# Start of the projection phase: norm gain spread by a matmul, three transpose bank pairs, first low-part weights on GpSimd, and a new order of early work on every engine

A Trainium2 kernel in raw Bass, reviewed for correctness before it was run.

## The reference

~~~python
import math
import jax, jax.numpy as jnp
from jax import lax
import numpy as np
D_MODEL = 1024
BATCH = 1
SEQ = 1024
DEPTH = 1
CHUNK = 64
N_META = 16
D_MIX = D_MODEL
D_A = D_MIX // 2
HEAD_A = 64
H_A = D_A // HEAD_A
LORA_W = 64
LORA_A = 64
LORA_G = 128
DECAY_SCALE = math.exp(-0.5)
GN_EPS_A = 64e-5
D_B = D_MIX - D_A
H_B = 4
HEAD_B = D_B // H_B
ROPE_BASE = 10000.0
GN_EPS_B = 1e-5
P_A = 3 * D_A + LORA_W + LORA_A + LORA_G
P_B = 4 * D_B
P_IN = P_A + P_B
N_GROUPS = 4
EXPERTS_PER_GROUP = 8
N_EXPERTS = N_GROUPS * EXPERTS_PER_GROUP
TOP_K = 2
D_EXPERT = 512
MOE_BLOCK = 128
NORM_EPS = 1e-6
kernel_name = 'hybrid_rwkv7_retention_hmoe'
def rmsnorm(x, g):
    xf = x.astype(jnp.float32)
    y = xf * lax.rsqrt(jnp.mean(xf * xf, axis=-1, keepdims=True) + NORM_EPS)
    return (y * g.astype(jnp.float32)).astype(x.dtype)
def head_norm(y, eps):
    mean = jnp.mean(y, axis=-1, keepdims=True)
    var = jnp.mean(jnp.square(y - mean), axis=-1, keepdims=True)
    return (y - mean) * lax.rsqrt(var + eps)
def rwkv7_mix(z, mu, decay_w0, decay_up, iclr_a0, iclr_up, gate_up, k_k, k_a, r_k, ln_w, ln_b):
    zf = z.astype(jnp.float32)
    z_prev = jnp.pad(zf, ((0, 0), (1, 0), (0, 0)))[:, :-1]
    zs = zf + (z_prev - zf) * mu
    offs = [D_A, 2 * D_A, 3 * D_A, 3 * D_A + LORA_W, 3 * D_A + LORA_W + LORA_A]
    r, k, v, w_lo, a_lo, g_lo = jnp.split(zs, offs, axis=-1)
    log_w = -DECAY_SCALE * jax.nn.sigmoid(decay_w0 + jnp.tanh(w_lo) @ decay_up)
    a = jax.nn.sigmoid(iclr_a0 + a_lo @ iclr_up)
    g = jax.nn.sigmoid(g_lo) @ gate_up
    B_, L_, _ = r.shape
    hs = lambda t: t.reshape(B_, L_, H_A, HEAD_A)
    r, k, v, a, log_w = hs(r), hs(k), hs(v), hs(a), hs(log_w)
    kk = k * k_k.reshape(H_A, HEAD_A)
    kk = kk / jnp.maximum(jnp.sqrt(jnp.sum(kk * kk, axis=-1, keepdims=True)), 1e-12)
    k = k * (1.0 + (a - 1.0) * k_a.reshape(H_A, HEAD_A))
    w = jnp.exp(log_w)
    def step(S, inp):
        r_t, w_t, k_t, v_t, kk_t, b_t = inp
        S = (S * w_t[:, :, None, :]
             + jnp.einsum('bhvk,bhk->bhv', S, -kk_t)[..., None] * b_t[:, :, None, :]
             + v_t[..., None] * k_t[:, :, None, :])
        return S, jnp.einsum('bhvk,bhk->bhv', S, r_t)
    xs = tuple(jnp.moveaxis(t, 1, 0) for t in (r, w, k, v, kk, kk * a))
    S0 = jnp.zeros((B_, H_A, HEAD_A, HEAD_A), jnp.float32)
    _, y = lax.scan(step, S0, xs)
    y = jnp.moveaxis(y, 0, 1)
    y = head_norm(y, GN_EPS_A).reshape(B_, L_, D_A) * ln_w + ln_b
    bonus = jnp.sum(r * k * r_k.reshape(H_A, HEAD_A), axis=-1, keepdims=True) * v
    return (y + bonus.reshape(B_, L_, D_A)) * g
def retention_mix(z, gn_w):
    zf = z.astype(jnp.float32)
    q, k, v, g = jnp.split(zf, 4, axis=-1)
    B_, L_, _ = q.shape
    q = q.reshape(B_, L_, H_B, HEAD_B)
    k = k.reshape(B_, L_, H_B, HEAD_B)
    v = v.reshape(B_, L_, H_B, HEAD_B)
    pos = jnp.arange(L_, dtype=jnp.float32)
    inv_freq = ROPE_BASE ** (-jnp.arange(0, HEAD_B, 2, dtype=jnp.float32) / HEAD_B)
    ang = pos[:, None] * inv_freq[None, :]
    cos = jnp.cos(ang)[None, :, None, :]
    sin = jnp.sin(ang)[None, :, None, :]
    def rope(t):
        t1, t2 = jnp.split(t, 2, axis=-1)
        return jnp.concatenate([t1 * cos - t2 * sin, t1 * sin + t2 * cos], axis=-1)
    q = rope(q)
    k = rope(k) * (HEAD_B ** -0.5)
    pad = (-L_) % CHUNK
    n_chunks = (L_ + pad) // CHUNK
    def chunked(t):
        t = jnp.pad(t, ((0, 0), (pad, 0), (0, 0), (0, 0)))
        return t.reshape(B_, n_chunks, CHUNK, H_B, HEAD_B).transpose(1, 0, 3, 2, 4)
    qc, kc, vc = chunked(q), chunked(k), chunked(v)
    log_gamma = jnp.log1p(-jnp.exp2(-5.0 - jnp.arange(H_B, dtype=jnp.float32)))
    idx = jnp.arange(CHUNK)
    rel = idx[:, None] - idx[None, :]
    decay_in = jnp.where(rel >= 0, jnp.exp(log_gamma[:, None, None] * jnp.maximum(rel, 0).astype(jnp.float32)), 0.0)
    q_decay = jnp.exp(log_gamma[:, None] * (idx + 1).astype(jnp.float32))
    k_decay = jnp.exp(log_gamma[:, None] * (CHUNK - 1 - idx).astype(jnp.float32))
    chunk_decay = jnp.exp(log_gamma * CHUNK)
    scores = jnp.einsum('nbhcd,nbhmd->nbhcm', qc, kc) * decay_in
    inner = jnp.einsum('nbhcm,nbhme->nbhce', scores, vc)
    def step(R, inp):
        q_c, k_c, v_c = inp
        cross = jnp.einsum('bhcd,bhde->bhce', q_c, R) * q_decay[None, :, :, None]
        R = R * chunk_decay[None, :, None, None] + jnp.einsum('bhmd,bhme->bhde', k_c * k_decay[None, :, :, None], v_c)
        return R, cross
    R0 = jnp.zeros((B_, H_B, HEAD_B, HEAD_B), jnp.float32)
    _, cross = lax.scan(step, R0, (qc, kc, vc))
    y = (inner + cross).transpose(1, 0, 3, 2, 4).reshape(B_, n_chunks * CHUNK, H_B, HEAD_B)[:, pad:]
    y = head_norm(y, GN_EPS_B).reshape(B_, L_, D_B) * gn_w
    return y * jax.nn.silu(g)
def hier_moe(u, w_rg, b_rg, w_re, b_re, w_gate, w_up, w_down):
    B_, L_, D_ = u.shape
    T = B_ * L_
    uf = u.reshape(T, D_)
    group_prob = jax.nn.softmax((uf @ w_rg).astype(jnp.float32) + b_rg.astype(jnp.float32), axis=-1)
    g_p, g_idx = lax.top_k(group_prob, 1)
    exp_logits = ((uf @ w_re).astype(jnp.float32) + b_re.astype(jnp.float32)).reshape(T, N_GROUPS, EXPERTS_PER_GROUP)
    exp_logits = exp_logits[jnp.arange(T), g_idx[:, 0]]
    e_p, e_idx = lax.top_k(jax.nn.softmax(exp_logits, axis=-1), TOP_K)
    weight = g_p * e_p / jnp.sum(e_p, axis=-1, keepdims=True)
    expert = g_idx * EXPERTS_PER_GROUP + e_idx
    n_assign = T * TOP_K
    e_flat = expert.reshape(-1).astype(jnp.int32)
    w_flat = weight.reshape(-1)
    tok_flat = jnp.repeat(jnp.arange(T, dtype=jnp.int32), TOP_K)
    order = jnp.argsort(e_flat)
    e_s, w_s, tok_s = e_flat[order], w_flat[order], tok_flat[order]
    counts = jnp.zeros((N_EXPERTS,), jnp.int32).at[e_flat].add(1)
    padded = (counts + MOE_BLOCK - 1) // MOE_BLOCK * MOE_BLOCK
    pad_end = jnp.cumsum(padded)
    pad_start = pad_end - padded
    raw_start = jnp.cumsum(counts) - counts
    dest = pad_start[e_s] + jnp.arange(n_assign, dtype=jnp.int32) - raw_start[e_s]
    n_blocks = -(-(n_assign + N_EXPERTS * (MOE_BLOCK - 1)) // MOE_BLOCK)
    n_rows = n_blocks * MOE_BLOCK
    row_tok = jnp.zeros((n_rows,), jnp.int32).at[dest].set(tok_s)
    row_w = jnp.zeros((n_rows,), jnp.float32).at[dest].set(w_s)
    block_expert = jnp.minimum(jnp.searchsorted(pad_end, jnp.arange(n_blocks, dtype=jnp.int32) * MOE_BLOCK, side='right'), N_EXPERTS - 1)
    x_rows = uf[row_tok].reshape(n_blocks, MOE_BLOCK, D_)
    def run_block(args):
        xb, e = args
        hid = jax.nn.silu(xb @ w_gate[e]) * (xb @ w_up[e])
        return hid @ w_down[e]
    y_rows = lax.map(run_block, (x_rows, block_expert)).reshape(n_rows, D_)
    out = jnp.zeros((T, D_), u.dtype).at[row_tok].add(y_rows * row_w[:, None].astype(u.dtype))
    return out.reshape(B_, L_, D_)
def setup_inputs(seed: int = 0) -> dict:
    key = jax.random.key(seed)
    ks = iter(jax.random.split(key, 32))
    f32 = jnp.float32
    nrm = lambda shape, scale: jax.random.normal(next(ks), shape, f32) * scale
    D = D_MODEL
    return {
        'x': nrm((BATCH, SEQ, D), 1.0),
        'meta_tokens': nrm((N_META, D), 1.0),
        'norm_mix': 1.0 + nrm((DEPTH, D), 0.02),
        'w_in': nrm((DEPTH, D, P_IN), D ** -0.5),
        'shift_mu': jax.random.uniform(next(ks), (DEPTH, P_A), f32, 0.1, 0.9),
        'decay_w0': jax.random.uniform(next(ks), (DEPTH, D_A), f32, -3.0, 3.0),
        'decay_up': nrm((DEPTH, LORA_W, D_A), 0.5 * LORA_W ** -0.5),
        'iclr_a0': nrm((DEPTH, D_A), 0.5),
        'iclr_up': nrm((DEPTH, LORA_A, D_A), 0.5 * LORA_A ** -0.5),
        'gate_up': nrm((DEPTH, LORA_G, D_A), LORA_G ** -0.5),
        'k_k': 0.85 + nrm((DEPTH, D_A), 0.05),
        'k_a': 1.0 + nrm((DEPTH, D_A), 0.05),
        'r_k': nrm((DEPTH, D_A), 0.1),
        'ln_w_a': 1.0 + nrm((DEPTH, D_A), 0.02),
        'ln_b_a': nrm((DEPTH, D_A), 0.02),
        'gn_w_b': 1.0 + nrm((DEPTH, D_B), 0.02),
        'w_out': nrm((DEPTH, D_MIX, D), D_MIX ** -0.5),
        'norm_ffn': 1.0 + nrm((DEPTH, D), 0.02),
        'router_group_w': nrm((DEPTH, D, N_GROUPS), D ** -0.5),
        'router_group_b': nrm((DEPTH, N_GROUPS), 0.01),
        'router_expert_w': nrm((DEPTH, D, N_EXPERTS), D ** -0.5),
        'router_expert_b': nrm((DEPTH, N_EXPERTS), 0.01),
        'moe_w_gate': nrm((DEPTH, N_EXPERTS, D, D_EXPERT), D ** -0.5),
        'moe_w_up': nrm((DEPTH, N_EXPERTS, D, D_EXPERT), D ** -0.5),
        'moe_w_down': nrm((DEPTH, N_EXPERTS, D_EXPERT, D), D_EXPERT ** -0.5),
        'norm_final': 1.0 + nrm((D,), 0.02),
    }
def reference(x, meta_tokens, norm_mix, w_in, shift_mu, decay_w0, decay_up, iclr_a0, iclr_up, gate_up,
              k_k, k_a, r_k, ln_w_a, ln_b_a, gn_w_b, w_out, norm_ffn, router_group_w, router_group_b,
              router_expert_w, router_expert_b, moe_w_gate, moe_w_up, moe_w_down, norm_final):
    B_ = x.shape[0]
    meta = jnp.broadcast_to(meta_tokens[None].astype(x.dtype), (B_, N_META, x.shape[-1]))
    h = jnp.concatenate([meta, x], axis=1)
    for i in range(DEPTH):
        u = rmsnorm(h, norm_mix[i])
        z = u @ w_in[i]
        y_a = rwkv7_mix(z[..., :P_A], shift_mu[i], decay_w0[i], decay_up[i], iclr_a0[i], iclr_up[i], gate_up[i],
                        k_k[i], k_a[i], r_k[i], ln_w_a[i], ln_b_a[i])
        y_b = retention_mix(z[..., P_A:], gn_w_b[i])
        mixed = jnp.concatenate([y_a, y_b], axis=-1).astype(h.dtype)
        h = h + mixed @ w_out[i]
        u = rmsnorm(h, norm_ffn[i])
        h = h + hier_moe(u, router_group_w[i], router_group_b[i], router_expert_w[i], router_expert_b[i],
                         moe_w_gate[i], moe_w_up[i], moe_w_down[i])
    return rmsnorm(h, norm_final)[:, N_META:]
_drawn_inputs = setup_inputs
def setup_inputs(seed=0):
    import zlib
    import numpy as np
    out = dict(_drawn_inputs(seed))
    spreads = {}
    factors = {'k_k': 12.132,
     'ln_w_a': 11.381,
     'ln_b_a': 12.337,
     'gn_w_b': 9.553,
     'router_group_b': 19.445,
     'router_expert_b': 21.707,
     'norm_final': 7.85,
     'norm_ffn': 3.857}
    for name, (base, spread) in spreads.items():
        noise = np.random.default_rng([zlib.crc32(name.encode()), seed]).standard_normal(out[name].shape)
        drawn = base * np.exp(spread * noise) if base else spread * noise
        out[name] = __import__('jax').numpy.asarray(drawn.astype(out[name].dtype))
    for name, factor in factors.items():
        out[name] = (out[name] * factor).astype(out[name].dtype)
    return out
~~~

## The kernel before

This version passed the check below.

Parts that the change does not touch are left out, as marked.

~~~python
from contextlib import ExitStack
import math
import numpy as np
import concourse.bass as bass
from concourse import mybir
F32, F32R, I32 = mybir.dt.float32, mybir.dt.float32r, mybir.dt.int32
ACT = mybir.ActivationFunctionType
ALU = mybir.AluOpType
X = mybir.AxisListType.X
P = 128
D = 1024
KD = D // P
SEQ = 1024
N_META = 16
NT = SEQ // P + 1
NTX = SEQ // P
TOK = N_META + SEQ
ROWS = NT * P
C = 64
DA, HA, HEAD_A = 512, 8, 64
DB, HB, HEAD_B = 512, 4, 128
PA, PB = 3 * DA + 256, 4 * DB
PIN = PA + PB
N_GROUPS, PER_GROUP, NE = 4, 8, 32
NR = N_GROUPS + NE
DE = 512
KE = DE // P
DECAY = math.exp(-0.5)
EXTRA = (2 * SEQ - 1) // P
NBLK = NE + EXTRA
SUB = 16
BLOCKS = [("w", 0), ("g", 0)] + [(kind, q) for q in range(4) for kind in "krv"]
BLOCKS += [(kind, p) for qk in "qk" for p in range(2) for kind in (f"{qk}a", f"{qk}b")]
BLOCKS += [("rg", i) for i in range(4)] + [("rv", i) for i in range(4)]
NB = len(BLOCKS)
EXPERT_AT = np.arange(NE).reshape(N_GROUPS, PER_GROUP).T.reshape(-1)
EARLY = NE - N_GROUPS
SHIFTED = 14
RANGES = ((0, 352), (352, 696), (696, TOK))
UNITS = [(n, r) for r in range(3) for n in range(2)] + [(n, r) for n in range(2, NB) for r in range(3)]
UNIT_NO = {u: i for i, u in enumerate(UNITS)}
Z_BANKS = 3
FM_ROWS = ("decay_w0", "iclr_a0", "k_k", "k_a", "r_k", "gn_w_b")
FM_NAMES = ("a", "b", "k", "r", "q", "kr")
TM_NAMES = ("v", "a", "bh", "kh", "kd", "rv", "rg", "gate", "bonus")
FM_ALL = 4 * len(FM_NAMES) + 4
RB_ROW, QM_ROW = TM_NAMES.index("gate"), TM_NAMES.index("gate") + 1
TM_META = ("v", "bh", "kh", "kd", "rv")
CROSSED = ("v", "bh", "kh")
# ... lines 50 to 57 left out
M_ROWS = {"ld_t": 1, "ld": 2, "ak_t": 3, "inv_1": 4, "inv_2": 5, "inv_3": 6, "inv_4": 7, "inv": 8}
M_PRODUCTS = {"g": 1, "memory": 2, "q": 3, "l2": 4, "l4": 5, "l8": 6, "inv4": 7, "inv8": 8, "w": 9, "state": 10}
M_COPIES = {"memory": 1, "q": 2, "l2": 4, "l4": 6, "l8": 7, "w": 8, "state": 9}
CONST_PARTS = [
# ... lines 62 to 66 left out
ROUTE_PARTS = [
# ... lines 68 to 76 left out
CONST_AT, NCONST = places(CONST_PARTS)
ROUTE_AT, NROUTE = places(ROUTE_PARTS)
# ... lines 79 to 135 left out
FILL = fills()
META_TURNS = [(name, q) for q in range(4) for name in ("bh", "kh", "v")]
META_TURNS += [("kd", p, a) for p in range(2) for a in range(2)] + [("rv", i) for i in range(4)]
META_NO = {name: i for i, name in enumerate(META_TURNS)}
KEPT = ("consts_loaded", "x_rows_loaded0", "x_rows_loaded1", "w_gate_loaded1", "w_down_loaded0", "w_up_loaded1",
        "tm_rv_stored", "inv_stored", "meta_stored0", "meta_stored1", "meta_stored2", "x_turned", "x_hi_ready", "x_lo_ready", "gate_hi_ready", "up_hi_ready",
        "gate_lo_ready", "gate_done", "up_lo_ready")
MATRIX = 4 * KD * DE
def layer(nc, d, out):
    with ExitStack() as top:
        sems = {}
        def sem(name):
            if name not in sems:
                sems[name] = nc.alloc_semaphore(name=name)
# ... lines 150 to 156 left out
        def tile(stack, name, shape, dt=F32):
            return stack.enter_context(nc.sbuf_tensor(name, shape, dt))
        scr = lambda name, shape, dt=F32: nc.dram_tensor(name, shape, dt, kind="Internal").ap()
# ... lines 160 to 167 left out
        ps = top.enter_context(nc.psum_tensor("ps", [P, 8, 512], F32))
# ... lines 169 to 207 left out
ZEROS_FROM = 4
SOLVE_US = {("v", 3): 9.0, ("bonus", 3): 4.0, 16: 1.5}
# ... lines 210 to 223 left out
SOLVE = solve_steps()
SOLVE_EARLY = SOLVE["bonus", 3].stop - 1
FIRST_ROWS = 16
# ... lines 227 to 230 left out
def project(nc, d, env):
# ... lines 232 to 234 left out
    with ExitStack() as s:
# ... lines 236 to 290 left out
        sum_at, coef_at, rn_meta_at, meta_at = 0, 64, 96, lambda i: P + P * (i % 3)
        def z_of(n, r_):
            c0, c1 = RANGES[r_]
            return ps[:, UNIT_NO[n, r_] % Z_BANKS, 0:c1 - c0]
        def z_after(n):
            return UNIT_NO[n, 2] + 1
        N_SH = 3 * SHIFTED
        RG_FREE = (("tm_gate_stored", 64), ("tm_bonus_stored", 64), ("tm_rg_stored0", 16), ("tm_rg_stored1", 16))
# ... lines 299 to 306 left out
        def meta_rows(name, i):
            at = TM_META.index(name) * DA + i * P
            return tm_meta_dram[:, at:at + P]
        def kd_rows(p):
            at = TM_NAMES.index("kd") * DA + p * 2 * HEAD_B
            return tm_dram[:, at:at + 2 * HEAD_B].rearrange("(t p) (h c) -> p t h c", p=P, c=HEAD_B)
        def kd_meta_rows(p, a):
            at = TM_META.index("kd") * DA + p * 2 * HEAD_B
            return tm_meta_dram[:, at:at + 2 * HEAD_B].rearrange("m (h a c) -> m a h c", a=2, c=C)[:, a]
        with nc.Block() as block:
            @block.sync
            def _(sp):
                def load_w(n):
                    if n >= 3:
                        sp.wait_ge(sem("z_ready"), z_after(n - 3))
                    sp.dma_start(w_raw[n % 3][:], d["w_in"][n]).then_inc(sem(f"w_loaded{n % 3}"), 16)
                def load_x(t):
                    sp.dma_start(h_in[t], x[(t - 1) * P:t * P, :]).then_inc(sem(f"h_loaded{t}"), 16)
                def param(dst, src):
# ... lines 326 to 337 left out
                def store_meta(name):
                    i = META_NO[name]
                    sp.wait_ge(sem("meta_taken"), i + 1)
                    dst = kd_meta_rows(*name[1:]) if name[0] == "kd" else meta_rows(*name)
                    src = m_stage[0:N_META, i % 3, :]
                    if name[0] == "kd":
                        src = src.rearrange("m (h c) -> m h c", c=C)
                    sp.dma_start(dst, src).then_inc(sem(f"meta_stored{i % 3}"), 16)
                sp.dma_start(h_in[0][0:N_META, :], d["meta_tokens"]).then_inc(sem("h_loaded0"), 16)
                load_x(1)
                sp.dma_start(gain, d["norm_mix"].partition_broadcast(P)).then_inc(sem("gain_loaded"), 16)
                sp.dma_start(ident, d["consts"][:, 0:P]).then_inc(sem("ident_loaded"), 16)
                load_x(2)
                load_w(0)
                load_x(3)
                load_w(1)
                sp.dma_start(fp[:], d["fm_params"]).then_inc(sem("fp_loaded"), 16)
                for t in range(4, NT):
                    load_x(t)
                load_w(2)
                sp.dma_start(consts[:, P:], d["consts"][:, P:]).then_inc(sem("consts_loaded"), 16)
                param(lora_up[0:C, :], d["decay_up"])
                param(lora_up[C:P, :], d["iclr_up"])
                param(gate_up[:], d["gate_up"])
                param(ln_rows[:, 0, :], d["ln_w_a"].partition_broadcast(P))
                param(ln_rows[:, 1, :], d["ln_b_a"].partition_broadcast(P))
                for n in range(1, NB):
                    kind, i = BLOCKS[n]
# ... lines 366 to 471 left out
            def _(act):
                def square(t):
                    w = N_META if t == 0 else P
                    act.wait_ge(sem(f"h_loaded{t}"), 16)
                    act.activation(squares[t % 5][0:w, :], h_in[t][0:w, :], ACT.Square, scale=D ** -0.5,
                                   accum_out=stat[0:w, 0, t:t + 1]).then_inc(sem("mean_square"), 1)
                    act.wait_ge(sem("mean_square"), t + 1)
                    act.activation(stat[0:w, 1, t:t + 1], stat[0:w, 0, t:t + 1], ACT.Copy, bias=1e-6).then_inc(sem("mean_eps"), 1)
                def high(t):
                    w = N_META if t == 0 else P
                    b_ = 3 + 2 * (t % 2)
                    act.wait_ge(sem("u_turned"), t + 1)
                    act.activation(u_hi[:, :, tile_cols(t)].rearrange("p (a k) t -> p a k t", a=2),
                                   ps[:, b_:b_ + 2, 0:4 * w].rearrange("p a (k t) -> p a k t", k=4),
                                   ACT.Copy).then_inc(sem("u_hi_ready"), 1)
                def split(n):
                    act.wait_ge(sem(f"w_loaded{n % 3}"), 16 * (n // 3 + 1))
                    if n >= 3:
                        act.wait_ge(sem("z_ready"), z_after(n - 3))
                    act.activation(w_hi[n % 3][:], w_raw[n % 3][:], ACT.Copy).then_inc(sem("w_hi_ready"), 1)
                def scaled(n, r_):
                    c0, c1 = RANGES[r_]
                    act.wait_ge(sem("z_ready"), UNIT_NO[n, r_] + 1)
                    if n >= 2:
                        act.wait_ge(sem("zs_done"), z_after(n - 2))
                    act.activation(shifted[n % 2][:, 1 + c0:1 + c1], z_of(n, r_), ACT.Copy, scale=mu[:, n:n + 1]
                                   ).then_inc(sem("z_scaled"), 1)
                def lora_tanh(r_):
                    c0, c1 = RANGES[r_]
                    act.wait_ge(sem("zs_done"), UNIT_NO[0, r_] + 1)
                    act.activation(lora[0:C, c0:c1], lora[0:C, c0:c1], ACT.Tanh).then_inc(sem("lora_ready"), 1)
# ... lines 503 to 540 left out
                def spread_rnorm(q):
# ... lines 542 to 544 left out
                    act.activation(rnx.rearrange("p (t h c) -> p t h c", h=2, c=C),
                                   rn[:, 1:NT, :].unsqueeze(3).to_broadcast([P, NTX, 2, C]), ACT.Copy).then_inc(sem("rnx_ready"), 1)
                def turned(name, dst, stored, f=0):
                    i = FILL[(*name, f)]
# ... lines 549 to 574 left out
                def keys_turned(p, a):
# ... lines 576 to 589 left out
                    act.wait_ge(sem(f"meta_stored{i % 3}"), 16 * (i // 3))
                    act.wait_ge(sem("meta_taken"), i)
                    for h in range(2):
                        ins = act.activation(m_stage[0:N_META, i % 3, h * C:(h + 1) * C],
                                             meta_small[0:N_META, meta_at(i) + h * C:meta_at(i) + (h + 1) * C],
                                             ACT.Copy, scale=cst("k_decay_meta")[0:N_META, 2 * p + h:2 * p + h + 1])
                        ins.then_inc(sem("kd_meta_half" if h == 0 else "meta_taken"), 1)
                square(0)
                square(1)
                square(2)
                high(0)
                square(3)
                high(1)
                split(0)
                high(2)
                square(4)
                high(3)
                split(1)
                for t in range(4, 7):
                    square(t + 1)
                    high(t)
                scaled(0, 0)
                scaled(1, 0)
                lora_tanh(0)
                gate_tanh(0)
                square(8)
                high(7)
                split(2)
                high(8)
                for r_ in (1, 2):
                    scaled(0, r_)
                    scaled(1, r_)
                    lora_tanh(r_)
                    gate_tanh(r_)
                split(3)
                def plain(n, r_, dst):
                    c0, c1 = RANGES[r_]
                    act.wait_ge(sem("z_ready"), UNIT_NO[n, r_] + 1)
                    act.activation(dst[:, c0:c1], z_of(n, r_), ACT.Copy).then_inc(sem("zr_done"), 1)
                for n in range(2, NB):
                    kind, i = BLOCKS[n]
# ... lines 631 to 685 left out
                    elif kind == "rg":
                        for r_ in range(3):
                            c0, c1 = RANGES[r_]
                            act.wait_ge(sem("z_ready"), UNIT_NO[n, r_] + 1)
                            if r_ == 0:
                                if i == 0:
                                    act.wait_ge(sem("rope_products"), 16)
                                elif i >= 2:
                                    act.wait_ge(sem("rg_ready"), i - 1)
                            act.activation(rg_t[i % 2][:, c0:c1], z_of(n, r_), ACT.Tanh, scale=0.5).then_inc(sem("rg_tanh"), 1)
                            act.activation(rg_s[i % 2][:, c0:c1], z_of(n, r_), ACT.Copy, scale=halved["gn_w_b"][:, i:i + 1]
                                           ).then_inc(sem("zr_done"), 1)
# ... lines 698 to 706 left out
                    else:
                        for r_ in range(3):
# ... lines 709 to 722 left out
                            if r_ == 1:
                                if n + 2 < NB:
                                    split(n + 2)
                                if i == 0:
                                    for f in range(2):
                                        turned(("rg", 3), tm_rg[3], RG_FREE[3], f)
                for f in range(2):
                    turned(("rv", 3), tm_rv[3], ("tm_kd_stored", 32), f)
                meta_turned(("rv", 3))
            @block.gpsimd
            def _(pool):
                pool.memset(zero[:], 0.0).then_inc(sem("zeroed"), 1)
                pool.memset(half[:], -0.5).then_inc(sem("half_ready"), 1)
                pool.wait_ge(sem("half_ready"), 1)
                for t in range(NT):
                    w = N_META if t == 0 else P
                    pool.wait_ge(sem("mean_eps"), t + 1)
                    pool.tensor_tensor(stat[0:w, 2, t:t + 1], stat[0:w, 1, t:t + 1], half[0:w, 0:1], ALU.pow
                                       ).then_inc(sem("rstd_ready"), 1)
                for q in range(4):
                    pool.wait_ge(sem("kk_max"), 2 * (q + 1))
                    if q > 0:
                        pool.wait_ge(sem("rnx_ready"), q)
                        pool.wait_ge(sem("rn_meta_done"), q)
                    pool.tensor_tensor(rn[:, 1:NT, :].rearrange("p t h -> p (t h)"), km[:, 1:NT, :].rearrange("p t h -> p (t h)"),
                                       half[:], ALU.pow).then_inc(sem("rn_ready"), 1)
                    pool.tensor_tensor(rn[0:N_META, 0, :], km[0:N_META, 0, :], half[0:N_META, 0:2], ALU.pow).then_inc(sem("rn_ready"), 1)
            @block.vector
            def _(dve):
# ... lines 752 to 754 left out
                dve.memset(e_m[:, 0:1], 1.0).then_inc(sem("padded"), 1)
                dve.memset(mask[:], 1.0).then_inc(sem("mask_ones"), 1)
                dve.wait_ge(sem("mask_ones"), 1)
                dve.memset(mask[:, 0:1], 0.0).then_inc(sem("padded"), 1)
                dve.memset(by_chunk(mask)[:, :, 0:1], 0.0).then_inc(sem("padded"), 1)
                def norm(t):
                    w = N_META if t == 0 else P
                    dve.wait_ge(sem("rstd_ready"), t + 1)
                    if t == 0:
                        dve.wait_ge(sem("gain_loaded"), 16)
                    if t >= 4:
                        dve.wait_ge(sem("u_turned"), t - 3)
                    dve.scalar_tensor_tensor(u[t % 4][0:w, :], h_in[t][0:w, :], stat[0:w, 2, t:t + 1], gain[0:w, :],
                                             ALU.mult, ALU.mult).then_inc(sem("u_ready"), 1)
                def low_rows(t):
                    w, b_ = N_META if t == 0 else P, 3 + 2 * (t % 2)
                    four = lambda ap: ap.rearrange("p (a k) t -> p a k t", a=2)
                    dve.wait_ge(sem("u_hi_ready"), t + 1)
                    dve.tensor_tensor(four(u_lo[:, :, tile_cols(t)]), ps[:, b_:b_ + 2, 0:4 * w].rearrange("p a (k t) -> p a k t", k=4),
                                      four(u_hi[:, :, tile_cols(t)].bitcast(F32)), ALU.subtract).then_inc(sem("u_lo_ready"), 1)
                def low(n):
                    dve.wait_ge(sem("w_hi_ready"), n + 1)
                    dve.tensor_tensor(w_lo[n % 3][:], w_raw[n % 3][:], w_hi[n % 3][:].bitcast(F32), ALU.subtract
                                      ).then_inc(sem("w_lo_ready"), 1)
                def shift(n, r_, dst):
                    c0, c1 = RANGES[r_]
                    dve.wait_ge(sem("z_scaled"), UNIT_NO[n, r_] + 1)
                    dve.scalar_tensor_tensor(dst[:, c0:c1], z_of(n, r_), om[:, n:n + 1], shifted[n % 2][:, c0:c1],
                                             ALU.mult, ALU.add).then_inc(sem("zs_done"), 1)
                def gate_half(r_):
                    c0, c1 = RANGES[r_]
                    dve.wait_ge(sem("gate_tanh"), r_ + 1)
                    dve.tensor_scalar(g_t[:, c0:c1], g_t[:, c0:c1], 0.5, 0.5, ALU.mult, ALU.add).then_inc(sem("g_ready"), 1)
                norm(0)
                norm(1)
                low_rows(0)
                norm(2)
                norm(3)
                low_rows(1)
                low_rows(2)
                low(0)
                low_rows(3)
                low(1)
                dve.wait_ge(sem("fp_loaded"), 16)
                dve.tensor_scalar(om, mu, -1.0, 1.0, ALU.mult, ALU.add).then_inc(sem("derived"), 1)
                dve.tensor_scalar(fq[:, SHIFTED:SHIFTED + 4 * len(FM_ROWS)], fp[:, SHIFTED:], 0.5, None, ALU.mult).then_inc(sem("derived"), 1)
                dve.tensor_scalar(one_less_ka, raw["k_a"], -0.5, 1.0, ALU.mult, ALU.add).then_inc(sem("derived"), 1)
                norm(4)
                for t in range(4, 7):
                    norm(t + 1)
                    low_rows(t)
                dve.wait_ge(sem("derived"), 3)
                dve.wait_ge(sem("padded"), 6)
                shift(0, 0, lora)
                shift(1, 0, g_t)
                gate_half(0)
                norm(8)
                low_rows(7)
                low(2)
                low_rows(8)
                for r_ in (1, 2):
                    shift(0, r_, lora)
                    shift(1, r_, g_t)
                    gate_half(r_)
                low(3)
                def turned(name, dst, stored):
                    i = FILL[(*name, 1)]
                    dve.wait_ge(sem("filled"), i + 1)
# ... lines 823 to 955 left out
                def rope(j):
# ... lines 957 to 974 left out
                    dve.wait_ge(sem("rope_products"), 4 * j + 2)
                    dve.tensor_tensor(o1[:, cols], o1[:, cols], t1[:, cols], ALU.subtract).then_inc(sem("rope_ready"), 1)
                    for dst, z, table in ((o2, za, sin), (t2, zb, cos)):
                        dve.tensor_tensor(dst[:, cols], z[:, cols], table[:, cols], ALU.mult).then_inc(sem("rope_products"), 1)
# ... lines 979 to 991 left out
                for n in range(2, NB):
# ... lines 993 to 1036 left out
                    else:
# ... lines 1038 to 1043 left out
                        if n == 15:
                            solve(SOLVE["v", 3])
                            bonus(3)
                            low(17)
                            solve(SOLVE["bonus", 3])
                            gates(3)
# ... lines 1050 to 1053 left out
                        if n >= 16:
                            solve(SOLVE[n])
                            if n + 2 < NB:
                                low(n + 2)
                        if n >= 17:
                            solve(SOLVE["low", n])
            @block.tensor
            def _(pe):
                pe.wait_ge(sem("ident_loaded"), 16)
                def turn(t):
                    w, b_ = N_META if t == 0 else P, 3 + 2 * (t % 2)
                    if t >= 2:
                        pe.wait_ge(sem("u_lo_ready"), t - 1)
                    pe.wait_ge(sem("u_ready"), t + 1)
                    for k_ in range(KD):
                        last = pe.transpose(ps[:, b_ + k_ // 4, (k_ % 4) * w:(k_ % 4 + 1) * w],
                                            u[t % 4][0:w, k_ * P:(k_ + 1) * P], ident[0:w, 0:w])
                    last.then_inc(sem("u_turned"), 1)
                def unit(n, r_):
                    no = UNIT_NO[n, r_]
                    c0, c1 = RANGES[r_]
                    if no >= Z_BANKS:
                        before = no - Z_BANKS
                        if before < N_SH:
                            pe.wait_ge(sem("zs_done"), before + 1)
                        else:
                            pe.wait_ge(sem("zr_done"), before + 1 - N_SH)
                    for k_ in range(KD):
                        for i, (w, a) in enumerate(((w_hi, u_hi), (w_hi, u_lo), (w_lo, u_hi))):
                            mm = pe.matmul(z_of(n, r_), w[n % 3][:, k_, :], a[:, k_, c0:c1],
                                           start=(k_ == 0 and i == 0), stop=(k_ == KD - 1 and i == 2))
                    mm.then_inc(sem("z_ready"), 1)
                def weights(n):
                    pe.wait_ge(sem("w_hi_ready"), n + 1)
                    pe.wait_ge(sem("w_lo_ready"), n + 1)
                def lora_ups(q, r_):
                    c0, c1 = RANGES[r_]
                    if q == 0:
                        pe.wait_ge(sem("lora_ready"), r_ + 1)
                        pe.wait_ge(sem("params_loaded"), 16 * 5)
                    if q > 0 or r_ > 0:
                        pe.wait_ge(sem("ta_ready"), 3 * q + r_)
                    for half_, bank in ((0, 3), (1, 4)):
                        rows = slice(half_ * C, (half_ + 1) * C)
                        mm = pe.matmul(ps[:, bank, 0:c1 - c0], lora_up[rows, q * P:(q + 1) * P], lora[rows, c0:c1], start=True, stop=True)
                    mm.then_inc(sem("lora_up_done"), 1)
                def kk_sum(q):
# ... lines 1101 to 1103 left out
                    at = sum_at
                    for j in range(NT):
                        w = N_META if j == 0 else P
                        mm = pe.matmul(meta_small[0:w, at + 2 * j:at + 2 * j + 2], kk2[:, tile_cols(j)], cst("head_of"), start=True, stop=True)
# ... lines 1108 to 1160 left out
                def turn_block(name, src, meta=True):
# ... lines 1162 to 1166 left out
                    if meta:
# ... lines 1168 to 1170 left out
                        if name[0] == "bh":
                            pe.wait_ge(sem("coef_kept"), name[1] + 1)
                        pe.transpose(meta_small[0:N_META, meta_at(i):meta_at(i) + P], src[:, 0:N_META], ident
                                     ).then_inc(sem("meta_turned"), 1)
                def after_k(q, r_):
# ... lines 1176 to 1178 left out
                    if r_ == 1:
                        pe.wait_ge(sem("b_h_ready"), 2 * (q + 1))
                        turn_block(("bh", q), b_h)
                    if r_ == 2:
                        pe.wait_ge(sem("k_h_ready"), 2 * (q + 1))
                        turn_block(("kh", q), k_h)
                def after_r(q):
                    pe.wait_ge(sem("zs_done"), z_after(4 + 3 * q))
                    turn_block(("v", q), v)
                turn(0)
                turn(1)
                turn(2)
                turn(3)
                weights(0)
                pe.wait_ge(sem("u_hi_ready"), 4)
                pe.wait_ge(sem("u_lo_ready"), 4)
                unit(0, 0)
                turn(4)
                turn(5)
                weights(1)
                unit(1, 0)
                turn(6)
                pe.wait_ge(sem("u_hi_ready"), 7)
                pe.wait_ge(sem("u_lo_ready"), 7)
                unit(0, 1)
                turn(7)
                turn(8)
                unit(1, 1)
                pe.wait_ge(sem("u_hi_ready"), 9)
                pe.wait_ge(sem("u_lo_ready"), 9)
                unit(0, 2)
                unit(1, 2)
                pe.wait_ge(sem("consts_loaded"), 16)
                for n in range(2, NB):
                    kind, i = BLOCKS[n]
                    weights(n)
                    for r_ in range(3):
                        unit(n, r_)
                        if kind == "k":
                            if i > 0 and r_ == 0:
# ... lines 1219 to 1260 left out
FIRST_HALF, LAST_HALF = 1, 0
COUNT_BANK, ROWS_BANK = 2, 3
GATE_CUT, DOWN_CUT = 6, 3
def mix(nc, d, env):
# ... lines 1265 to 1273 left out
    BIG = 1e30
    with ExitStack() as s:
# ... lines 1276 to 1340 left out
        with nc.Block() as block:
            @block.sync
            def _(sp):
# ... lines 1344 to 1378 left out
                w_rows = d["w_out"].rearrange("(k p) n -> p k n", p=P)
                sp.dma_start(w_raw[:, 4:8, :], w_rows[:, 4:8, :]).then_inc(sem("w_out_loaded1"), 16)
                def load_next(t):
                    sp.wait_ge(sem("g_b_done"), t - 1)
# ... lines 1383 to 1400 left out
                load_inv(2)
                sp.dma_start(w_raw[:, 0:4, :], w_rows[:, 0:4, :]).then_inc(sem("w_out_loaded0"), 16)
                load_tm(1, "gate", "bonus")
                sp.dma_start(gain[:], d["norm_ffn"].partition_broadcast(P)).then_inc(sem("router_loaded"), 16)
                sp.dma_start(ffn_gain[:], d["ffn_gain"]).then_inc(sem("router_loaded"), 16)
                sp.dma_start(router_b[:, 0:N_GROUPS], d["router_group_b"].partition_broadcast(P)).then_inc(sem("router_loaded"), 16)
                sp.dma_start(router_b[:, N_GROUPS:NR], d["router_expert_b"].partition_broadcast(P)).then_inc(sem("router_loaded"), 16)
                sp.dma_start(router_w[:, :, 0:N_GROUPS], d["router_group_w"].rearrange("(k p) n -> p k n", p=P)).then_inc(sem("router_loaded"), 16)
                sp.dma_start(router_w[:, :, N_GROUPS:NR], d["router_expert_w"].rearrange("(k p) n -> p k n", p=P)).then_inc(sem("router_loaded"), 16)
# ... lines 1410 to 1463 left out
            def _(pool):
# ... lines 1465 to 1476 left out
                for k in range(4):
                    pool.wait_ge(sem("w_out_hi_ready"), k + 5)
                    pool.tensor_tensor(w_lo[:, k, :], w_raw[:, k, :], w_hi[:, k, :].bitcast(F32), ALU.subtract).then_inc(sem("w_out_lo_ready_a"), 1)
                for t in range(2, NT):
                    rstd_b(t)
                    rstd_a(t - 1)
                    rstd_h(t - 1)
                def by_gain(c):
                    cols = slice(c * 512, (c + 1) * 512)
                    pool.wait_ge(sem("h2_ready"), 2 * NTX - 1 + c)
                    pool.wait_ge(sem("router_loaded"), 16 * 6)
                    pool.tensor_tensor(h_in[:, cols], h2[:, cols], gain[:, cols], ALU.mult).then_inc(sem("h2_by_gain"), 1)
                rstd_a(NTX)
                by_gain(0)
# ... lines 1491 to 1623 left out
            def _(dve):
# ... lines 1625 to 1696 left out
                def last_variance():
                    dve.wait_ge(sem("half_squared"), 2)
                    dve.scalar_tensor_tensor(stat[:, 7, 0:1], stat[:, 7, 2:3], 1e-6, stat[:, 7, 3:4], ALU.add, ALU.add).then_inc(sem("var_h"), 1)
                def norm(n):
                    dve.wait_ge(sem("h2_ready"), 2 * n)
                    dve.wait_ge(sem("rstd_h"), n)
                    dve.wait_ge(sem("router_loaded"), 16 * 6)
                    dve.scalar_tensor_tensor(u2[:], h2[:], stat[:, 7, 1:2], gain[:], ALU.mult, ALU.mult).then_inc(sem("u2_ready"), 1)
                def scaled_router():
                    dve.wait_ge(sem("router_loaded"), 16 * 6)
# ... lines 1707 to 1932 left out
                dve.tensor_tensor(first_gate_lo[:, 0:KD // 2, :], first_raw[0][:, 0:KD // 2, :], first_gate_hi[:, 0:KD // 2, :].bitcast(F32),
                                  ALU.subtract).then_inc(sem("gate_lo_half_ready"), 1)
                dve.tensor_tensor(first_gate_lo[:, KD // 2:6, :], first_raw[0][:, KD // 2:6, :], first_gate_hi[:, KD // 2:6, :].bitcast(F32),
                                  ALU.subtract).then_inc(sem("gate_lo_half_ready"), 1)
                dve.tensor_tensor(first_gate_lo[:, 6:, :], first_raw[0][:, 6:, :], first_gate_hi[:, 6:, :].bitcast(F32),
                                  ALU.subtract).then_inc(sem("gate_lo_ready"), 1)
                dve.wait_ge(sem("x_hi_ready"), 1)
                dve.tensor_tensor(x_lo[:], ps[:, 4:6, :].rearrange("p a (k t) -> p (a k) t", t=P), x_hi[:].bitcast(F32), ALU.subtract
                                  ).then_inc(sem("x_lo_ready"), 1)
                dve.wait_ge(sem("up_hi_ready"), 1)
                dve.tensor_tensor(first_up_lo[:], first_raw[1][:], first_up_hi[:].bitcast(F32), ALU.subtract).then_inc(sem("up_lo_ready"), 1)
                dve.wait_ge(sem("gate_lo_half_ready"), 2)
                dve.wait_ge(sem("gate_lo_ready"), 1)
# ... lines 1946 to 1948 left out
            def _(pe):
# ... lines 1950 to 1959 left out
                QUARTERS = ((0, 0), (1, 1), (0, 1), (1, 0))
# ... lines 1961 to 1992 left out
                def to_features_by_two(banks, lhs, rhs):
# ... lines 1994 to 1998 left out
                    return mm
                def to_features(banks, pairs):
                    for q in range(4):
                        for n, (lhs, rhs) in enumerate(pairs):
# ... lines 2003 to 2370 left out
def dispatch_and_experts(nc, d, out, env):
# ... lines 2372 to 2375 left out
    NTR = NT - 1
    with ExitStack() as outer:
# ... lines 2378 to 2393 left out
        with ExitStack() as s:
# ... lines 2395 to 2417 left out
            BY_PRODUCT = (1, 3, 5, 6)
# ... lines 2419 to 2459 left out
            with nc.Block() as block:
                @block.sync
                def _(sp):
# ... lines 2463 to 2466 left out
                    sp.dma_start(down_raw[1][:], one(wd_v, 1)).then_inc(sem("w_down_loaded1"), 16)
                    sp.dma_start(gain[:], d["norm_final"].partition_broadcast(P)).then_inc(sem("last_gain_loaded"), 16)
                    def gate_up(e, b):
                        sp.wait_ge(sem("gate_done"), e - 1)
# ... lines 2471 to 2510 left out
                def _(pool):
                    def bring_x(e):
                        if e >= 2:
                            pool.wait_ge(sem("x_turned"), e - 1)
                        pool.indirect_dma_start(x_rows[e % 2][:], None, u2_dram, bass.IndirectOffsetOnAxis(ap=slot_row[:, e:e + 1], axis=0)
                                                ).then_inc(sem(f"x_rows_loaded{e % 2}"), 16)
                    def low(name, e):
                        raw, lo, hi, cut = matrices[name]
                        pool.wait_ge(sem(f"{name}_hi_ready"), e + 1)
                        pool.tensor_tensor(lo[e % 2][:, cut:, :], raw[e % 2][:, cut:, :], hi[:, cut:, :].bitcast(F32),
                                           ALU.subtract).then_inc(sem(f"{name}_lo2_ready"), 1)
                    for e in range(NE):
                        if e + 2 < NE:
# ... lines 2524 to 2570 left out
                def _(act):
                    def high(name, e, b):
                        raw, lo, hi, cut = matrices[name]
                        if not is_first(e):
# ... lines 2575 to 2642 left out
                    for i, t in enumerate(BY_PRODUCT):
                        act.activation(diagonal[:, i, :], ident, ACT.Copy, scale=lower_weight[:, 1, t:t + 1]).then_inc(sem("diagonals_ready"), 1)
                    for t in range(NTR):
                        rows_added(act, t)
# ... lines 2647 to 2651 left out
                def _(dve):
                    def low(name, e, b, whole=False):
                        raw, lo, hi, cut = matrices[name]
                        cut = None if whole else cut
                        dve.wait_ge(sem(f"{name}_hi_ready"), e + 1)
                        dve.tensor_tensor(lo[b][:, :cut, :], raw[b][:, :cut, :], hi[:, :cut, :].bitcast(F32),
                                          ALU.subtract).then_inc(sem(f"{name}_lo_ready"), 1)
                    def turned_x(e):
                        dve.wait_ge(sem("x_hi_ready"), e + 1)
                        dve.tensor_tensor(x_lo[:], ps[:, 4:6, :].rearrange("p a (k t) -> p (a k) t", t=P), x_hi[:].bitcast(F32),
                                          ALU.subtract).then_inc(sem("x_lo_ready"), 1)
                    def turned_hid(e):
                        dve.wait_ge(sem("hid_hi_ready"), e + 1)
                        hi, lo = (x_hi[:, 0:KE, :], x_lo[:, 0:KE, :]) if isinstance(e, int) and e == NE - 1 else (hid_hi[:], hid_lo[:])
                        dve.tensor_tensor(lo, ps[:, 2, :].rearrange("p (k t) -> p k t", t=P), hi.bitcast(F32), ALU.subtract).then_inc(sem("hid_lo_ready"), 1)
                    def half_hid(e):
                        dve.wait_ge(sem("act_t_ready"), e + 1)
# ... lines 2669 to 2685 left out
                    def last_low(part, done):
                        ks = slice(part * KE // 2, (part + 1) * KE // 2)
                        dve.wait_ge(sem("down_hi_ready"), NE)
                        dve.tensor_tensor(down_lo[1][:, ks, :], down_raw[1][:, ks, :], down_hi_last[:, ks, :].bitcast(F32),
                                          ALU.subtract).then_inc(sem(done), 1)
                    left_steps = [0]
                    def step(ins):
# ... lines 2693 to 2703 left out
                    def weights_begun():
                        gl = logits[:, :, 0:N_GROUPS]
                        red(g_max[:], gl, ALU.max)
                        dve.tensor_tensor(g_exp[:], gl, over_last(g_max[:], N_GROUPS), ALU.subtract).then_inc(sem("g_exp_in"), 1)
                        dve.tensor_tensor(e_gap[:], e_max[:, 1], e_max[:, 0], ALU.subtract).then_inc(sem("e_gap_ready"), 1)
                    def weights():
                        dve.wait_ge(sem("g_exp_ready"), 1)
                        red(g_prob[:], g_exp[:])
# ... lines 2712 to 2929 left out
_NAMES = ['x', 'meta_tokens', 'norm_mix', 'w_in', 'shift_mu', 'decay_w0', 'decay_up', 'iclr_a0', 'iclr_up', 'gate_up',
          'k_k', 'k_a', 'r_k', 'ln_w_a', 'ln_b_a', 'gn_w_b', 'w_out', 'norm_ffn', 'router_group_w', 'router_group_b',
          'router_expert_w', 'router_expert_b', 'moe_w_gate', 'moe_w_up', 'moe_w_down', 'norm_final']
def kernel(**inputs):
# ... lines 2934 to 2958 left out
    for name, a in arrays.items():
        data[name] = nc.dram_tensor("in_" + name, a.shape, mybir.dt.from_np(a.dtype), kind="ExternalInput").ap()
    out = nc.dram_tensor("out_rows", (SEQ, D), F32, kind="ExternalOutput").ap()
# ... lines 2962 to 2965 left out
~~~

## The change

The change shortens the ramp before the first projection matmuls. The norm gain is loaded as one row and spread over the partitions by a matmul against a row of ones. The token transposes rotate through three pairs of PSUM banks instead of two, and GpSimd computes the low part of the first weight block. Loads, squares, norms and splits are reordered so that each engine gets its inputs sooner, and a few warm-up matmuls keep the tensor engine active.

~~~diff
--- before.py
+++ after.py
@@ -312,8 +312,10 @@
             return tm_dram[:, at:at + 2 * HEAD_B].rearrange("(t p) (h c) -> p t h c", p=P, c=HEAD_B)
         def kd_meta_rows(p, a):
             at = TM_META.index("kd") * DA + p * 2 * HEAD_B
             return tm_meta_dram[:, at:at + 2 * HEAD_B].rearrange("m (h a c) -> m a h c", a=2, c=C)[:, a]
+        def turn_bank(t):
+            return 2 + 2 * (t % 3)
         with nc.Block() as block:
             @block.sync
             def _(sp):
                 def load_w(n):
@@ -344,16 +346,17 @@
                         src = src.rearrange("m (h c) -> m h c", c=C)
                     sp.dma_start(dst, src).then_inc(sem(f"meta_stored{i % 3}"), 16)
                 sp.dma_start(h_in[0][0:N_META, :], d["meta_tokens"]).then_inc(sem("h_loaded0"), 16)
                 load_x(1)
-                sp.dma_start(gain, d["norm_mix"].partition_broadcast(P)).then_inc(sem("gain_loaded"), 16)
+                sp.dma_start(gain[0:1, :], d["norm_mix"].partition_broadcast(1)).then_inc(sem("gain_loaded"), 16)
                 sp.dma_start(ident, d["consts"][:, 0:P]).then_inc(sem("ident_loaded"), 16)
                 load_x(2)
+                load_x(3)
                 load_w(0)
-                load_x(3)
+                load_x(4)
                 load_w(1)
                 sp.dma_start(fp[:], d["fm_params"]).then_inc(sem("fp_loaded"), 16)
-                for t in range(4, NT):
+                for t in range(5, NT):
                     load_x(t)
                 load_w(2)
                 sp.dma_start(consts[:, P:], d["consts"][:, P:]).then_inc(sem("consts_loaded"), 16)
                 param(lora_up[0:C, :], d["decay_up"])
@@ -478,9 +481,9 @@
                     act.wait_ge(sem("mean_square"), t + 1)
                     act.activation(stat[0:w, 1, t:t + 1], stat[0:w, 0, t:t + 1], ACT.Copy, bias=1e-6).then_inc(sem("mean_eps"), 1)
                 def high(t):
                     w = N_META if t == 0 else P
-                    b_ = 3 + 2 * (t % 2)
+                    b_ = turn_bank(t)
                     act.wait_ge(sem("u_turned"), t + 1)
                     act.activation(u_hi[:, :, tile_cols(t)].rearrange("p (a k) t -> p a k t", a=2),
                                    ps[:, b_:b_ + 2, 0:4 * w].rearrange("p a (k t) -> p a k t", k=4),
                                    ACT.Copy).then_inc(sem("u_hi_ready"), 1)
@@ -595,27 +598,30 @@
                                              ACT.Copy, scale=cst("k_decay_meta")[0:N_META, 2 * p + h:2 * p + h + 1])
                         ins.then_inc(sem("kd_meta_half" if h == 0 else "meta_taken"), 1)
                 square(0)
                 square(1)
+                high(0)
                 square(2)
-                high(0)
                 square(3)
                 high(1)
                 split(0)
                 high(2)
+                high(3)
                 square(4)
-                high(3)
                 split(1)
+                square(5)
+                square(6)
                 for t in range(4, 7):
-                    square(t + 1)
                     high(t)
+                act.wait_ge(sem("fp_loaded"), 16)
                 scaled(0, 0)
+                square(7)
                 scaled(1, 0)
+                square(8)
                 lora_tanh(0)
                 gate_tanh(0)
-                square(8)
+                split(2)
                 high(7)
-                split(2)
                 high(8)
                 for r_ in (1, 2):
                     scaled(0, r_)
                     scaled(1, r_)
@@ -732,14 +738,18 @@
             @block.gpsimd
             def _(pool):
                 pool.memset(zero[:], 0.0).then_inc(sem("zeroed"), 1)
                 pool.memset(half[:], -0.5).then_inc(sem("half_ready"), 1)
+                pool.memset(m_stage[0:1, 0, :], 1.0).then_inc(sem("one_row"), 1)
                 pool.wait_ge(sem("half_ready"), 1)
                 for t in range(NT):
                     w = N_META if t == 0 else P
                     pool.wait_ge(sem("mean_eps"), t + 1)
                     pool.tensor_tensor(stat[0:w, 2, t:t + 1], stat[0:w, 1, t:t + 1], half[0:w, 0:1], ALU.pow
                                        ).then_inc(sem("rstd_ready"), 1)
+                    if t == 3:
+                        pool.wait_ge(sem("w_hi_ready"), 1)
+                        pool.tensor_tensor(w_lo[0][:], w_raw[0][:], w_hi[0][:].bitcast(F32), ALU.subtract).then_inc(sem("first_w_lo"), 1)
                 for q in range(4):
                     pool.wait_ge(sem("kk_max"), 2 * (q + 1))
                     if q > 0:
                         pool.wait_ge(sem("rnx_ready"), q)
@@ -760,15 +770,15 @@
                 def norm(t):
                     w = N_META if t == 0 else P
                     dve.wait_ge(sem("rstd_ready"), t + 1)
                     if t == 0:
-                        dve.wait_ge(sem("gain_loaded"), 16)
+                        dve.wait_ge(sem("gain_ready"), 1)
                     if t >= 4:
                         dve.wait_ge(sem("u_turned"), t - 3)
                     dve.scalar_tensor_tensor(u[t % 4][0:w, :], h_in[t][0:w, :], stat[0:w, 2, t:t + 1], gain[0:w, :],
                                              ALU.mult, ALU.mult).then_inc(sem("u_ready"), 1)
                 def low_rows(t):
-                    w, b_ = N_META if t == 0 else P, 3 + 2 * (t % 2)
+                    w, b_ = N_META if t == 0 else P, turn_bank(t)
                     four = lambda ap: ap.rearrange("p (a k) t -> p a k t", a=2)
                     dve.wait_ge(sem("u_hi_ready"), t + 1)
                     dve.tensor_tensor(four(u_lo[:, :, tile_cols(t)]), ps[:, b_:b_ + 2, 0:4 * w].rearrange("p a (k t) -> p a k t", k=4),
                                       four(u_hi[:, :, tile_cols(t)].bitcast(F32)), ALU.subtract).then_inc(sem("u_lo_ready"), 1)
@@ -784,34 +794,38 @@
                 def gate_half(r_):
                     c0, c1 = RANGES[r_]
                     dve.wait_ge(sem("gate_tanh"), r_ + 1)
                     dve.tensor_scalar(g_t[:, c0:c1], g_t[:, c0:c1], 0.5, 0.5, ALU.mult, ALU.add).then_inc(sem("g_ready"), 1)
+                dve.wait_ge(sem("gain_spread"), 1)
+                dve.tensor_copy(gain.rearrange("p (a c) -> p a c", a=2), ps[:, 0:2, :]).then_inc(sem("gain_ready"), 1)
                 norm(0)
                 norm(1)
                 low_rows(0)
                 norm(2)
                 norm(3)
                 low_rows(1)
                 low_rows(2)
-                low(0)
                 low_rows(3)
+                norm(4)
                 low(1)
+                norm(5)
+                norm(6)
+                low_rows(4)
+                low_rows(5)
+                low_rows(6)
                 dve.wait_ge(sem("fp_loaded"), 16)
                 dve.tensor_scalar(om, mu, -1.0, 1.0, ALU.mult, ALU.add).then_inc(sem("derived"), 1)
                 dve.tensor_scalar(fq[:, SHIFTED:SHIFTED + 4 * len(FM_ROWS)], fp[:, SHIFTED:], 0.5, None, ALU.mult).then_inc(sem("derived"), 1)
                 dve.tensor_scalar(one_less_ka, raw["k_a"], -0.5, 1.0, ALU.mult, ALU.add).then_inc(sem("derived"), 1)
-                norm(4)
-                for t in range(4, 7):
-                    norm(t + 1)
-                    low_rows(t)
+                norm(7)
                 dve.wait_ge(sem("derived"), 3)
                 dve.wait_ge(sem("padded"), 6)
                 shift(0, 0, lora)
+                norm(8)
                 shift(1, 0, g_t)
                 gate_half(0)
-                norm(8)
+                low(2)
                 low_rows(7)
-                low(2)
                 low_rows(8)
                 for r_ in (1, 2):
                     shift(0, r_, lora)
                     shift(1, r_, g_t)
@@ -1060,11 +1074,11 @@
             @block.tensor
             def _(pe):
                 pe.wait_ge(sem("ident_loaded"), 16)
                 def turn(t):
-                    w, b_ = N_META if t == 0 else P, 3 + 2 * (t % 2)
-                    if t >= 2:
-                        pe.wait_ge(sem("u_lo_ready"), t - 1)
+                    w, b_ = N_META if t == 0 else P, turn_bank(t)
+                    if t >= 3:
+                        pe.wait_ge(sem("u_lo_ready"), t - 2)
                     pe.wait_ge(sem("u_ready"), t + 1)
                     for k_ in range(KD):
                         last = pe.transpose(ps[:, b_ + k_ // 4, (k_ % 4) * w:(k_ % 4 + 1) * w],
                                             u[t % 4][0:w, k_ * P:(k_ + 1) * P], ident[0:w, 0:w])
@@ -1084,9 +1098,9 @@
                                            start=(k_ == 0 and i == 0), stop=(k_ == KD - 1 and i == 2))
                     mm.then_inc(sem("z_ready"), 1)
                 def weights(n):
                     pe.wait_ge(sem("w_hi_ready"), n + 1)
-                    pe.wait_ge(sem("w_lo_ready"), n + 1)
+                    pe.wait_ge(sem("w_lo_ready"), n)
                 def lora_ups(q, r_):
                     c0, c1 = RANGES[r_]
                     if q == 0:
                         pe.wait_ge(sem("lora_ready"), r_ + 1)
@@ -1184,21 +1198,44 @@
                         turn_block(("kh", q), k_h)
                 def after_r(q):
                     pe.wait_ge(sem("zs_done"), z_after(4 + 3 * q))
                     turn_block(("v", q), v)
+                def warm(n):
+                    for _ in range(n):
+                        pe.matmul(ps[:, 0, 0:P], ident, ident, start=True, stop=True)
+                def first_unit():
+                    pairs = ((w_hi, u_hi), (w_lo, u_hi), (w_hi, u_lo))
+                    pe.wait_ge(sem("w_hi_ready"), 1)
+                    pe.wait_ge(sem("u_hi_ready"), 4)
+                    for i, (w, a) in enumerate(pairs):
+                        if i == 1:
+                            pe.wait_ge(sem("first_w_lo"), 1)
+                        if i == 2:
+                            pe.wait_ge(sem("u_lo_ready"), 4)
+                        for k_ in range(KD):
+                            mm = pe.matmul(z_of(0, 0), w[0][:, k_, :], a[:, k_, RANGES[0][0]:RANGES[0][1]],
+                                           start=(i == 0 and k_ == 0), stop=(i == 2 and k_ == KD - 1))
+                    mm.then_inc(sem("z_ready"), 1)
+                pe.wait_ge(sem("gain_loaded"), 16)
+                pe.wait_ge(sem("one_row"), 1)
+                for c in range(2):
+                    mm = pe.matmul(ps[:, c, :], m_stage[0:1, 0, :], gain[0:1, c * 512:(c + 1) * 512], start=True, stop=True)
+                mm.then_inc(sem("gain_spread"), 1)
+                pe.wait_ge(sem("gain_ready"), 1)
+                warm(4)
                 turn(0)
+                warm(4)
                 turn(1)
+                warm(2)
                 turn(2)
                 turn(3)
-                weights(0)
-                pe.wait_ge(sem("u_hi_ready"), 4)
-                pe.wait_ge(sem("u_lo_ready"), 4)
-                unit(0, 0)
+                warm(2)
+                first_unit()
                 turn(4)
                 turn(5)
+                turn(6)
                 weights(1)
                 unit(1, 0)
-                turn(6)
                 pe.wait_ge(sem("u_hi_ready"), 7)
                 pe.wait_ge(sem("u_lo_ready"), 7)
                 unit(0, 1)
                 turn(7)
~~~

## The check

The check is the build for the chip, then a run in the instruction-level simulator with its race detector on. The run must end, and the outputs must be finite and agree with the reference within bounds. The ways it can end:

A. it passes
B. a data race: two accesses to the same memory (SBUF, PSUM or DRAM) that nothing orders, a PSUM bank conflict among them
C. a semaphore race: a wait that different increments can meet, or an increment or clear that is not ordered with a wait and can change what the wait sees
D. deadlock or hang: instructions wait on each other for ever, whether the build finds the cycle, the simulator stops, or the run times out
E. NaN or inf turns up in an output or on the way
F. wrong values: finite, but they differ from the reference by more than the check allows
G. a read of memory that was never written or still holds another tile's data, or an access out of bounds
H. the build refuses the kernel: no space, an operand or instruction that the hardware rules do not allow, or a check of the builder such as low-precision accumulation
I. the chip stops the program with an error

## The review, before the run

**Gain path.**
- The DMA fills `gain[0:1, :]` and Pool fills `m_stage[0:1, 0, :]`. PE waits on `gain_loaded` 16 and `one_row` 1, then writes banks 0 and 1.
- DVE waits on `gain_spread`, copies `ps[:, 0:2, :]` over `gain`, and `norm(0)` waits on `gain_ready`.
- PE also waits on `gain_ready` before `warm(4)` writes bank 0, so the PSUM reuse is ordered.
- The increment sits on the second matmul. PE matmuls complete in order, so DVE's overwrite of row 0 comes after both reads.
- Shapes are K=1, M=128, N=512, one bank each. Multiplying by 1.0 in fp32 keeps the gain.
- ACT next writes `m_stage` for meta turns, which PE turns much later in its program.

**Transpose banks.** `turn_bank` gives 2-3, 4-5, 6-7 in rotation.
- `turn(t)` for t >= 3 waits for `u_lo_ready` t-2, meaning `low_rows(t-3)` has finished with that pair. `low_rows` itself follows `high`.
- Bank 2 is also a z bank. Its first z unit is `unit(0, 1)`, number 2, which has no wait of its own. The last turn there before it is `turn(6)`, and PE waits for `u_hi_ready` 7 and `u_lo_ready` 7 first.
- `turn(7)` and `turn(8)` use 4-7 only.
- PE waits for both counts to reach 9 before `unit(0, 2)`. Later users of banks 3 to 7, such as `lora_ups` and `meta_small`, come after that.
- Bank 0 takes the spread, the warm-ups and then `first_unit`, all written by PE in order. `first_unit` begins with `start=True`.

**Weights.**
- Pool writes `w_lo[0]` after `w_hi_ready` 1, and `first_unit` waits on `first_w_lo`.
- DVE no longer runs `low(0)`, so `low(n)` brings `w_lo_ready` to n. `weights(n)` now waits for n, and `weights(0)` is no longer called.
- Block 3 reuses slot 0 only after `z_ready` 5, in both `load_w(3)` and `split(3)`. That follows Pool's reads through PE's wait.
- An equivalent Pool subtraction, with a bitcast input, already exists in `mix`.

**Counts.** Squares, highs, norms, low rows and turns each still run 0 to 8 once, in order. Splits run 0 to 3 and DVE lows 1 to 3. Every x tile is loaded once on its own semaphore.

**Deadlock trace.**
- Pool stops after rstd 3 for `split(0)`. That needs only `high(1)` and the weight load, not rstd 4.
- `norm(4)` needs `square(4)`, after `high(3)`, after `turn(3)`, which needs `u_lo_ready` 1 and `u_ready` 4.
- `turn(6)` needs `norm(6)`, which DVE issues before `low_rows(4)`. ACT issues `square(6)` before `high(4)`.
- `norm(7)` needs `square(7)` after `scaled(0, 0)`, which needs only `first_unit`.
- `norm(8)` needs `square(8)` after `scaled(1, 0)`, which needs `unit(1, 0)`. PE reaches that before `turn(7)`.
- `gate_half(0)`, `low(2)` and `low_rows(7)` match ACT's order of gate tanh, `split(2)`, `high(7)`. No cycle remains.

**Parameters.** Moving the `derived` work past `norm(4)` removes ACT's indirect order on `fp` through DVE. The new `act.wait_ge(sem("fp_loaded"), 16)` makes ACT wait for the load itself before `mu` is read. DVE still waits for `derived` 3 before the first shift, so later ACT readers of the derived rows are ordered through `zs_done`.

**Early buffers.**
- `u[t % 4]` is guarded by `u_turned` t-3.
- `square(7)` now follows `scaled(0, 0)`. Because `norm(7)` waits on it, it ends before DVE's `shift(0, 0, lora)`. Likewise `square(8)` ends before `shift(1, 0, g_t)`.

**Numerics.** `first_unit` sums the same 24 products in another order. Range 0 ends at column 352, inside tile 3, so four tiles suffice. Range 1 ends at 696, inside tile 6, so seven suffice.

**Least trust.** The omitted allocations: whether `m_stage` is plain F32 like `gain`, and whether `squares` or `gain` share memory with something the new order touches sooner. Nothing shown contradicts the change.

A 81%, B 6%, C 2%, D 2%, E 1%, F 2%, G 2%, H 3%, I 1%

Forecast: A

## The result

The version passed the check. It also gave the right result on a Trainium2 chip.

## Which parts matter

Each of these was run through the same check:

- the change without its part at lines 736 to 764 (from `pool.wait_ge(sem("half_ready"), 1)`) of the kernel before: deadlocked ("DeadlockException: Deadlock detected! / simulate(): machine quiescent with 62 timeline(s) still parked — deadlock: /   core 0 I-1157: parked on SemWait { wait: SyncWait { sync_type: semaphore, id: 181, ant_name: Some("mean_eps"), wait_mode: sem_ge_imm, wait_value: Some(3), wait_reg: None }, receive_overhead_ns: 35 }")
- the change without its part at lines 1064 to 1200 (from `w, b_ = N_META if t == 0 else P, 3 + 2 * (t % 2)`) of the kernel before: deadlocked ("DeadlockException: Deadlock detected! / simulate(): machine quiescent with 60 timeline(s) still parked — deadlock: /   core 0 I-1158: parked on SemWait { wait: SyncWait { sync_type: semaphore, id: 181, ant_name: Some("mean_eps"), wait_mode: sem_ge_imm, wait_value: Some(3), wait_reg: None }, receive_overhead_ns: 35 }")

## Why

**The spread gain, tested by two runs.** In PE's program `pe.wait_ge(sem("one_row"), 1)` stands before the spread matmuls, and those stand before `turn(0)`. In DVE's program `dve.wait_ge(sem("gain_spread"), 1)` stands before `norm(0)`. In ACT's program `high(0)`, which waits for `u_turned` 1, stands before `square(2)`, the step that brings `mean_eps` to 3.

Without the part at lines 736 to 764, nothing raises `one_row`. PE stops before the spread, DVE waits for `gain_spread`, ACT stops at `high(0)`, and Pool waits for `mean_eps` 3.

Without the part at lines 1064 to 1200, PE issues no spread matmuls. PE's `turn(0)` waits for `u_ready`, DVE stands earlier at `gain_spread`, and ACT and Pool stop at the same places. Both messages name `mean_eps` with `wait_value: Some(3)`, so the printed line shows a victim; the missing increment follows from the code.

In the full version, `pe.wait_ge(sem("gain_ready"), 1)` also keeps the warm-up matmuls out of bank 0 until DVE has copied it. Dropping that line would put a PE write beside a DVE read of one bank (not run). The Trainium skill, "PSUM — Partial Sum Buffer", says the chip reports such an overlap as an error.

**Three bank pairs.** `return 2 + 2 * (t % 3)` gives first banks 2, 4, 6, 2, 4, 6, 2, 4, 6. A pair returns after three turns, so `pe.wait_ge(sem("u_lo_ready"), t - 2)` for t >= 3 means that `low_rows(t-3)` is done. `turn`, `high` and `low_rows` all use the same function. With the old bank formula left in one of the three, that engine would read or write another pair (not run).

**Bank 2 is shared with z.** `UNIT_NO[0, 1]` is 2, so `unit(0, 1)` writes bank 2 with no bank wait of its own. `turn(6)` is the last turn in banks 2 and 3 before it. `pe.wait_ge(sem("u_hi_ready"), 7)` and `pe.wait_ge(sem("u_lo_ready"), 7)` close this, and `turn(7)` and `turn(8)` stay in banks 4 to 7.

**Weight counts.** DVE no longer runs `low(0)`, so after `low(n)` the count is n, which `weights(n)` now awaits. With the old `n + 1`, PE at `weights(1)` would need `low(2)`. DVE reaches `low(2)` only after `shift(1, 0, g_t)`, which needs `unit(1, 0)`, and that stands behind `weights(1)` on PE: a cycle (not run). Block 0 has its own `first_w_lo`, awaited before the `w_lo` products.

**`fp` on ACT.** Before the change, DVE waited for `fp_loaded` ahead of `norm(4)`, so ACT's `high(6)` implied the load. Now DVE waits after `low_rows(6)`, and that chain is gone. `act.wait_ge(sem("fp_loaded"), 16)` before `scaled(0, 0)` replaces it. Without that line, the chain through DVE would not order the load before ACT reads `mu` (not run).

**Issue order.** `norm(5)` and `norm(6)` come before `low_rows(4)` on DVE, and `square(5)` and `square(6)` before `high(4)` on ACT, so `turn(6)`, now ahead of `unit(1, 0)`, stands behind no `high` or `low_rows` later than those of tile 3. The `fp` load stands on the sync queue behind loads that wait on no semaphore.

**Not settled.** The two runs stop before any of the bank rotation, weight counts or `fp` order comes into play. For these the passing run reports no fault; the reasons above come from the code. Allocations in omitted lines cannot be checked, and no gain in time is shown.

## On a chip

Little is left open on correctness, since the result states that this version also gave the right result on a Trainium2 chip. How many runs that was, and whether the warm-up matmuls, the GpSimd subtraction and the new order save time there, rests on nothing shown.

## The review in hindsight

The review was right. Two steps decided it. It recounted the renumbered semaphore, as in "`low(n)` brings `w_lo_ready` to n". It then walked the order on ACT, DVE, PE and Pool in the deadlock trace, where a reordering like this is most exposed. It also saw that moving the `derived` work "removes ACT's indirect order on `fp`" through DVE and that the new wait makes ACT wait for the load itself.

At least one step was loose: "after `scaled(0, 0)`, which needs only `first_unit`". By the review's own later paragraph, ACT also waits for `fp_loaded` there. This does no harm, because the loads ahead of `fp` on the sync queue wait on no semaphore, so the load cannot join a cycle.

The place it trusted least, the omitted allocations, was a fair choice, as nothing printed could close it.

## What to carry to other kernels

When a plain load is replaced by a hand-off across several engines, check that every increment in the chain is present and does not itself stand behind a wait that depends on it; both runs with a part left out deadlocked on a missing one. The semaphore printed in a deadlock message may belong to a victim several engines away, so follow each parked engine back in its own code order to the increment that never comes. When PSUM banks change roles, order the accesses by bank across all engines, since the Trainium skill's page "PSUM — Partial Sum Buffer" says that the hardware does not arbitrate a collision.
